# A change to a kernel

A Trainium2 kernel in raw Bass. Each change is traced through the code before it is run; then its result is given, and at the end why.

## The inputs

From the reference program:

~~~python
D_MODEL = 1024
BATCH = 1
SEQ = 512
DEPTH = 2
CTX_LEN = 256
GRID_W = 64
D_MIX = D_MODEL
W_ATTN = D_MIX // 4
W_FOURIER = D_MIX // 4
W_CONV = D_MIX // 4
W_POOL = D_MIX // 4
HEAD_DIM = 64
N_Q_HEADS = W_ATTN // HEAD_DIM
N_KV_HEADS = 2
Q_PER_KV = N_Q_HEADS // N_KV_HEADS
N_FOURIER_HEADS = 4
FOURIER_HEAD_DIM = W_FOURIER // N_FOURIER_HEADS
CONV_WIDTH = 31
POOL_WINDOWS = (2, 4, 8, 16)
POOL_GROUP = W_POOL // len(POOL_WINDOWS)
D_FF = -(-(8 * D_MODEL) // (3 * 256)) * 256
ROPE_THETA = 10000.0
Q_BLOCK = 128
EPS = 1e-6
ATTN_SCALE = HEAD_DIM ** -0.5
OFF_Q = 0
OFF_K = OFF_Q + N_Q_HEADS * HEAD_DIM
OFF_V = OFF_K + N_KV_HEADS * HEAD_DIM
OFF_F = OFF_V + N_KV_HEADS * HEAD_DIM
OFF_C = OFF_F + W_FOURIER
OFF_P = OFF_C + 2 * W_CONV
D_IN = OFF_P + W_POOL
RET_HEADS = 8
RET_DK = 64
RET_DV = 128
RET_CHUNK = 128
CONV_W = 1024
CONV_K = 3
MLA_HEADS = 8
MLA_NOPE = 128
MLA_ROPE = 64
MLA_DV = 128
Q_LORA = 384
KV_LORA = 256
ATTN_BLOCK = 128
ROPE_BASE = 10000.0
def setup_inputs(seed=0):
    out = dict(first_inputs(seed))
    for name, value in second_inputs(seed + 1).items():
        if name != "x":
            out[name + "_2"] = value
    return out
def setup_inputs(seed=0):
    import zlib
    import numpy as np
    out = dict(_drawn_inputs(seed))
    spreads = {}
    factors = {'g_norm1': 3.294,
     'q_norm_g': 8.0,
     'k_norm_g': 8.0,
     'conv_dw_b': 4.54,
     'conv_ln_g': 6.771,
     'conv_ln_b': 6.039,
     'pool_scale': 5.072,
     'post_norm_2': 3.716,
     'even_conv_b_2': 30.727,
     'ret_gn_2': 6.412,
     'q_a_norm_2': 8.0,
     'kv_a_norm_2': 4.925}
    for name, (base, spread) in spreads.items():
        noise = np.random.default_rng([zlib.crc32(name.encode()), seed]).standard_normal(out[name].shape)
        drawn = base * np.exp(spread * noise) if base else spread * noise
        out[name] = __import__('jax').numpy.asarray(drawn.astype(out[name].dtype))
    for name, factor in factors.items():
        out[name] = (out[name] * factor).astype(out[name].dtype)
    return out
~~~

## The kernel

This version passes the check below. Parts that the changes do not touch are left out, as marked.

~~~python
from contextlib import ExitStack
import numpy as np
import concourse.bass as bass
from concourse import mybir
F32 = mybir.dt.float32
F32R = mybir.dt.float32r
BF16 = mybir.dt.bfloat16
I32 = mybir.dt.int32
ALU = mybir.AluOpType
ACT = mybir.ActivationFunctionType
AX = mybir.AxisListType
P = 128
NX, NC = 512, 256
NT = NX + NC
# ... lines 15 to 19 left out
RING = 4
SBUF_END = 229312
CONV = 31
HALO = CONV // 2
# ... lines 24 to 27 left out
ACC_AT = [0, NX + 2 * HALO]
# ... lines 29 to 33 left out
        self.name, self.kc, self.n, self.j0, self.at = name, kc, n, j0, at
# ... lines 35 to 49 left out
GEMM = {g.name: g for g in GEMMS}
# ... lines 51 to 70 left out
    bank, rank, b, used = [], [], 1, [0, 0]
# ... lines 72 to 84 left out
BANK, RANK = bank_table()
# ... lines 86 to 117 left out
        before = mod_before(k)
# ... lines 119 to 133 left out
TWO_FIRST = ("win0", "fin00", "oin")
THIRD = {GEMM[name].j0 + 2: name for name in TWO_FIRST}
# ... lines 136 to 148 left out
ORDER = ring_order()
# ... lines 150 to 176 left out
def wait(eng, sem, value):
    if value > 0:
        eng.wait_ge(sem, value)
# ... lines 180 to 190 left out
def chunk_base(l, i):
    return (28 if l else 0) + sum(len(pieces(pair)) for pair in pairs1(l)[:i])
def sum_column(l, i, qb, a):
    return 8 * sum(e < i for e in pair_ends(l)) + 2 * (pairs1(l)[i][1] % NX // P + qb) + a
def pair_ends(l):
    return {3: (0, 0, NX), 4: (0, NX, NC), 8: (2, 0, NX), 9: (2, NX, NC)} if l == 0 else {3: (0, 0, NX), 7: (2, 0, NX)}
# ... lines 197 to 218 stand in the diff
    for i in range(len(pairs1(l)) + 1):
        order += [s for s in BETWEEN[l].get((i, "a"), []) if s[0] in ("wf", "pool", "pointwise")]
        if i - 1 in ends:
            order.append(("end", i - 1))
        for c in range(3):
            order += [s for s in BETWEEN[l].get((i, c), []) if s[0] in ("wf", "pool", "pointwise")]
    return {what: k for k, what in enumerate(order)}
units2 = [(hp, qb) for hp in range(4) for qb in (0, 3, 1, 2)]
PT_AT = (0, 512, 896, 1152)
# ... lines 228 to 232 left out
TURN_OF = (0, 2, 1, 3)
SQUARE_AT = (1, 4, 5, 6, 7, 0, 2, 3)
SPLIT_LOW = ("fin00", "win1", "fin10", "eqk")
OPS, _at = {}, 0
for _name, _n in (("win0", 8), ("mix0", mix_ops(0)), ("fin00", 8), ("win1", 8), ("mix1", mix_ops(1)),
                  ("fin10", 8), ("eqk", 8), ("eg", 8), ("econv", 8), ("oin", 8), ("latent", 5), ("attn", 8), ("end", 0)):
    OPS[_name] = _at
    _at += _n
def build_program(nc, d):
    stack = ExitStack()
    with stack:
# ... lines 244 to 247 left out
        def sb(name, width, dt=F32):
# ... lines 249 to 255 left out
        XL = sb("operand_lo", DC * NT, F32R)[:, :].rearrange("p (c t) -> p c t", c=DC)
# ... lines 257 to 276 left out
        ident, ones = co("ident"), co("ones")
# ... lines 278 to 292 left out
        wf = smallw[:, 0:512].rearrange("p (k m) -> p k m", k=2)
# ... lines 294 to 296 left out
        W = [sb(f"work{s}", NT) for s in range(8)]
# ... lines 298 to 303 left out
        dft = [at("dft_x", 1024, F32, scratch_lo + 2 * NT * 4), at("dft_c", 512, F32, scratch_hi + 2 * NT * 4)]
        folds = W[7][:, :].rearrange("p (a t) -> p a t", a=2)
        LN = (glu[:, 0, :], glu[:, 1, :], W[6], W[6])
# ... lines 307 to 398 left out
        def wlo_of(j):
# ... lines 400 to 403 left out
                return ahead[name][p][1]
            return third[THIRD[j]][1] if j in THIRD else wlo[j % 2]
        def ps(name, width):
            return stack.enter_context(nc.psum_tensor(name, [P, width], F32))
        F, S = ps("prod0", 1024), ps("prod1", 2048)
        G = [F, S[:, 0:1024]]
        M0, M1, MM = S[:, 1024:2048], ps("misc1", 512), ps("misc2", 512)
        UB4 = M0[:, 0:HN], M0[:, 512:512 + HN], M1[:, 0:HN], MM[:, 0:HN]
        def sem(name):
            return stack.enter_context(nc.semaphore(name))
        ring_landed = [sem(f"ring_landed{s}") for s in range(RING)]
        panel_done = sem("panel_done")
        bank_free = [sem("bank_free0"), sem("bank_free1")]
        mod_step, shift_used, c_ready, c_landed = sem("mod_step"), sem("shift_used"), sem("c_ready"), sem("c_landed")
# ... lines 418 to 431 left out
        sq_ready, sq_used, sd_ready, rs_ready = sem("sq_ready"), sem("sq_used"), sem("sd_ready"), sem("rs_ready")
        square_ready, square_added = sem("square_ready"), sem("square_added")
        t_ready, operand, operand_lo, odd_lo = sem("t_ready"), sem("operand"), sem("operand_lo"), sem("odd_lo")
# ... lines 435 to 444 left out
        pair_scores, pair_negmax, pair_exp, pair_turned, pair_copied, pair_weighed = (
            sem("pair_scores"), sem("pair_negmax"), sem("pair_exp"), sem("pair_turned"), sem("pair_copied"),
# ... lines 447 to 455 left out
        ln_sum, ln_centered, ln_scaled, ln_act, pool_ready = (
            sem("ln_sum"), sem("ln_centered"), sem("ln_scaled"), sem("ln_act"), sem("pool_ready"))
# ... lines 458 to 524 left out
        def _(sp):
            sp.dma_start(par[:, :], d["par"]).then_inc(par_landed, 16)
            for s in range(4):
                sp.dma_start(X[:, 2 * s:2 * s + 2, :], d["xt"][:, 2 * s:2 * s + 2, :]).then_inc(x_landed[s], 16)
            def slot(r):
                if r < RING:
                    return
                kind, i = ORDER[r - RING]
                if kind == "panel" and i in HALVED:
# ... lines 534 to 536 left out
                    sp.wait_ge(w_lo, 3 * u + 2 + odd)
                    sp.wait_ge(sum_lo, 4 * u + (1 if odd else 4))
                elif kind == "panel":
                    sp.wait_ge(lo_ready, NTH[i])
                else:
                    sp.wait_ge(mod_step, mods_done(i))
            def load_mod(k):
                r = PLACE["mod", k]
                slot(r)
                sp.dma_start(ring[r % RING][:, 0:DC * P], d["wmod"][k - MOD_PE]).then_inc(ring_landed[r % RING], 16)
            def load_panel(j):
                r, g = PLACE["panel", j], next(g for g in GEMMS if j < g.j0 + g.n)
                slot(r)
                sp.dma_start(ring[r % RING][:, 0:g.kc * P], d[f"w{g.kc}"][g.at + j - g.j0]).then_inc(ring_landed[r % RING], 16)
            def load_own_mod(k):
                own = (k - MOD_RING) % 4 if k < MOD_WOUT else MOD_AT[k - MOD_WOUT][1]
                if k > MOD_WOUT:
                    if mod_before(k) is not None:
                        sp.wait_ge(mod_step, mods_done(mod_before(k)))
                    if own == 5:
                        sp.wait_ge(sum_lo, 4 * UNITS)
                    elif own == 6 and k >= MOD_LATE:
                        sp.wait_ge(panel_done, NTH[GEMM["fin10"].j0 + 2])
                    elif own == 6:
                        q = next(q for q in range(4) if MOD_AT[k - MOD_WOUT][0] <= last(f"fout0{q}"))
                        sp.wait_ge(h_lo, CHUNKS[0, q] + QUARTER[q])
                    elif k == MOD_NEXT + 1:
                        sp.wait_ge(rope_done, 8)
                elif k == MOD_WOUT:
                    sp.wait_ge(rope_done, 4)
                elif k >= MOD_RING + 4:
                    sp.wait_ge(mod_step, mods_done(k - 4))
                sp.dma_start(modw[own][:, :], d["wmod"][k - MOD_PE]).then_inc(modw_landed[own], 16)
            def load_pair(c):
                if c > 5:
                    sp.wait_ge(shift_used, 2 * (c - 6) + 1)
                sp.dma_start(mod_pair[(0, 1, 2, 3, 4, 5, 0, 2)[c]][:, :], d["wpair"][c]).then_inc(pair_landed[c], 16)
            def swap(k, chunk, tile):
                wait(sp, rope_done, k - 1)
                step, by = (2, 1) if k < 8 else (1, 32)
                for half in range(2 if k < 8 else P // by):
                    to, of = half, half ^ 1
                    rows = (lambda h: slice(h, P, 2)) if k < 8 else (lambda h: slice(by * h, by * h + by))
                    sp.dma_start(tile[rows(to)], chunk[rows(of)]).then_inc(swapped[k % 2], 16)
            def swaps_after(j):
                for l in range(2):
                    for c in {12: (2,), 13: (3,), 14: (4, 5)}.get(j - GEMM[f"win{l}"].j0, ()):
                        sp.wait_ge(qk_normed, 4 * l + c - 1)
# ... lines 585 to 604 left out
            for kind, j in ORDER[2:]:
# ... lines 606 to 610 left out
                if j == 3:
                    sp.wait_ge(shift_used, 6)
                    sp.dma_start(silu_c[:, :], d["c"]).then_inc(c_landed, 16)
                for l in range(2):
                    if j == GEMM[f"wout{l}"].j0 + 1:
                        sp.wait_ge(panel_done, NTH[last(f"win{l}")])
                        sp.dma_start(dft[0][:, :], d["dftx"]).then_inc(dft_landed[0], 16)
# ... lines 618 to 624 stand in the diff
                    for k in range(2):
                        own += 1
                        load_own_mod(own)
                for k in MOD_LOADS.get(j, []):
                    load_own_mod(k)
            for b in range(NX // P):
                for h in range(2):
                    sp.wait_ge(token_out, 2 * b + h + 1)
                    sp.dma_start(d["out"][:, b, NX * h:NX * h + NX], token_resid(h, b)).then_inc(out_landed, 16)
            sp.wait_ge(out_landed, 16 * 2 * (NX // P))
        @block.gpsimd
        def _(pool):
            def odd_lows(name):
                width = NT if name == "fin00" else NX
                for c in range(1, DC, 2):
                    pool.wait_ge(operand, OPS[name] + c + 1)
# ... lines 641 to 656 left out
            def fold_blocks(l):
                u, done, q = PR[:, 0:2, :], FOLDS * l, 2 * P
                pool.wait_ge(bank_free[BANK[GEMM[f"win{l}"].j0 + 9]], RANK[GEMM[f"win{l}"].j0 + 9])
                pool.wait_ge(bank_free[BANK[GEMM[f"win{l}"].j0 + 10]], RANK[GEMM[f"win{l}"].j0 + 10])
# ... lines 661 to 687 left out
        def _(pe):
            n = dict(sq=0, inst=0, rope=0, turn=0, added=0, direct=0, spread=0, fy=0)
            def panel(name, p, high, low, width, first, stop, order=range(DC), ready=None, signal=None):
# ... lines 691 to 693 left out
                if first == 0:
                    pe.wait_ge(lo_ready, NTH[j])
                    wait(pe, bank_free[b], RANK[j] - 1)
# ... lines 697 to 710 left out
            def big(name, high, low, width, ready=0, after=None, hidden=None, begin=0, panels=None):
                g = GEMM[name]
                def first_ready(k):
# ... lines 714 to 717 left out
                    else:
                        wait(pe, operand_lo, ready + k + 1)
# ... lines 720 to 766 left out
            def sum_squares(nchunks, width, sq_tiles, by_head=False, total=None, out=None, gap=0):
                out = MM if out is None else out
                h, nb = (2, width // P) if by_head else (1, width // P)
                sel = co("half") if by_head else ones[:, 0:1]
                wait(pe, sd_ready, n["inst"])
                if total is not None:
                    n["added"] += DC - 1
                    pe.wait_ge(square_added, n["added"])
                for c in range(nchunks):
                    if total is None:
                        n["direct"] += 1
                        pe.wait_ge(sq_ready, n["direct"])
                    square = sq_tiles[n["sq"] % 2] if total is None else total
                    for tb in range(nb):
                        t = tb * P + (gap if tb > 3 else 0)
                        mm = pe.matmul(out[:, h * tb:h * tb + h], square[:, t:t + P], sel,
                                       start=(c == 0 and tb == 0), stop=(c == nchunks - 1 and tb == nb - 1),
                                       skip_group_check=True)
                    mm.then_inc(sq_used, 1)
                    n["sq"] += 1
                n["inst"] += 1
# ... lines 788 to 794 left out
                r = sq_tiles[2 + n["spread"] % 2]
# ... lines 796 to 841 left out
            def attention():
                def scores(i):
                    hp, qb = units2[i]
                    nk = P * (qb + 1)
                    wait(pe, exp_done, 2 * (i - 1))
                    for a in range(2):
                        pe.matmul(unit_bank(i, a)[:, 0:nk], QN[:, 2 * hp + a, P * qb:P * qb + P], KN[:, 2 * hp + a, 0:nk],
                                  start=True, stop=False)
                    for a in range(2):
                        part = slice(64 * a, 64 * a + 64)
                        mm = pe.matmul(unit_bank(i, a)[:, 0:nk], QR[part, 2 * hp + qb // 2, P * (qb % 2):P * (qb % 2) + P],
                                       kr[part, 0:nk], start=False, stop=True)
                    mm.then_inc(scores_ready, 1)
                def turn_probs(i):
                    for a in range(2):
                        pe.wait_ge(probs_ready, 2 * i + a + 1)
                        wait(pe, probsT_copied, 2 * (i - 1) + a + 1)
# ... lines 859 to 862 left out
                def weigh(hp):
                    for a in range(2):
                        pe.wait_ge(probsT_copied, 2 * (4 * hp + 3) + a + 1)
                        wait(pe, gated, 2 * (hp - 1) + a + 1 if hp else 0)
                        for kb in range(4):
                            mm = pe.matmul((M1, MM)[a][:, kb * P:NX], VO[:, kb, (2 * hp + a) * P:(2 * hp + a + 1) * P],
                                           dprobsT[a][:, PT_AT[kb]:PT_AT[kb] + NX - P * kb], start=(kb == 0), stop=(kb == 3))
                        mm.then_inc(pv_done, 1)
                def oout(q, blocks):
                    h, j = q // 4, GEMM["oout"].j0 + q
                    pe.wait_ge(lo_ready, NTH[j])
                    for b in blocks:
                        for i in range(2):
                            k = 2 * (q % 4) + i
                            pe.wait_ge(operand_lo, OPS["attn"] + k + 1)
# ... lines 878 to 906 left out
            def mixers(l):
                width, segs = tok(l)
                g, pairs, ends, order = GEMM[f"win{l}"], pairs1(l), pair_ends(l), mix_order(l)
                ops, before, nb, fb = OPS[f"mix{l}"], 10 * l, width // P, 6 * l
                def ended(i):
                    return 4 * l + sorted(ends).index(i) + 1
                reader = [(bank_free[0], RANK[g.j0 + 12])] * 2
                def claim(*banks):
                    for b in banks:
                        pe.wait_ge(*reader[b])
# ... lines 917 to 926 left out
                def between(i, c):
                    for step in BETWEEN[l].get((i, c), []):
                        kind = step[0]
                        if kind == "panel":
                            _, p, first, stop = step
                            panel(f"win{l}", p, xh, xl, win_width(l, p), first, stop)
                        elif kind == "ft":
                            tb = step[1]
# ... lines 935 to 938 left out
                            pe.wait_ge(folded, FOLDS * l + (4 if tb < 4 else 6))
# ... lines 940 to 950 left out
                        elif kind == "dft":
                            _, s, a = step
                            claim(a)
                            pe.wait_ge(ft_copied, fb + nb)
                            pe.wait_ge(dft_landed[s], 16 * (l + 1))
                            for i in range((4, 2)[s]):
                                tb, r = (4 + i, i) if s else (i, TURN_OF[i])
                                for q in range(2):
                                    mm = pe.matmul(F[:, 512 * a + r * P:512 * a + r * P + P],
                                                   ftok[:, tb * 512 + a * 256 + q * P:tb * 512 + a * 256 + (q + 1) * P],
                                                   dft[s][:, (2 * r + q) * P:(2 * r + q + 1) * P], start=(q == 0), stop=(q == 1))
                            mm.then_inc(dft_used, 1)
# ... lines 963 to 979 stand in the diff
                            o, r = 512 * step[1], LN[2 + n["spread"] % 2]
                            for tb in range(nb):
                                t = o + tb * P + (ACC_AT[1] - NX if tb > 3 else 0)
                                mm = pe.transpose(F[:, t:t + P], r[:, tb * P:(tb + 1) * P], ident)
                            mm.then_inc(rb_ready, 1)
                            n["spread"] += 1
                            for a in (0, 1) if l == 0 else (step[1],):
                                reader[a] = (ln_scaled, l + 1)
                        elif kind == "wf":
                            _, m, b = step
# ... lines 990 to 992 left out
                        elif kind == "pointwise":
                            _, m, b = step
# ... lines 995 to 997 left out
                        elif kind == "pool":
                            _, m, b = step
                            pe.wait_ge(pool_ready, 2 * (l + 1))
                            product(kind, m, b, lambda k: wpl[:, m, :], lambda k, s: pp[:, m, PP_AT[s]:PP_AT[s] + segs[s][1]], 1)
                def scores(i):
                    h, q0, nq, k0, nk = pairs[i]
                    wait(pe, pair_exp, 2 * (before + i))
                    for qb in range(nq):
                        for c0 in range(0, nk, NX):
                            cn = min(NX, nk - c0)
                            for a in range(2):
                                rows, o = slice(64 * a, 64 * a + 64), 1024 * a + nk * qb + c0
                                mm = pe.matmul(S[:, o:o + cn], PR[rows, 2 + h // 2, q0 + P * qb:q0 + P * qb + P],
                                               PR[rows, 4 + h // 2, k0 + c0:k0 + c0 + cn], start=True, stop=True)
                    mm.then_inc(pair_scores, 1)
                def turn_probs(i, c):
                    at = chunk_base(l, i) + c
                    qb, first = pieces(pairs[i])[c]
                    if c == 0:
# ... lines 1017 to 1022 stand in the diff
                        mm = pe.transpose(M1[:, q * P:(q + 1) * P], W[2 * (i % 2) + q % 2][:, t:t + P], ident)
                    mm.then_inc(pair_turned, 1)
                def weigh(i, c):
                    h, q0, nq, k0, nk = pairs[i]
                    at = chunk_base(l, i) + c
                    qb, first = pieces(pairs[i])[c]
                    pe.wait_ge(pair_copied, at + 1)
                    if c == 0 and i - 1 in ends:
                        pe.wait_ge(weighed_scaled, ended(i - 1))
                    for q in range(4):
                        kb, a, t = k0 // P + first + q // 2, q % 2, q0 % NX + P * qb
                        mm = pe.matmul(MM[64 * a:64 * a + 64, t:t + P],
                                       vtok[:, kb * P + 64 * (h // 2):kb * P + 64 * (h // 2) + 64],
                                       probs_t[at % 3][:, q * P:(q + 1) * P], start=(first == 0 and q < 2),
                                       stop=(first == nk // P - 2 and q > 1))
                    mm.then_inc(pair_weighed, 1)
                def turn_inverse(i):
                    pe.wait_ge(inverse_spread, ended(i))
                    pe.wait_ge(pair_copied, chunk_base(l, i + 1))
# ... lines 1042 to 1044 left out
                def wout(p, first, stop):
                    def ready(k):
                        if k in (0, 1):
                            pe.wait_ge(operand_lo, ops + mix_ops(l) - (0 if k else 2 - l))
                    if first == 0 and p == 0:
                        claim(0)
                    panel(f"wout{l}", p, xh, xl, width, first, stop, WOUT_ORDER, ready)
                freed(pe, g.j0 + 10)
                pe.wait_ge(rope_done, n["rope"])
                pe.wait_ge(turn_copied, n["turn"])
# ... lines 1055 to 1072 stand in the diff
                wout(1, 3, 8)
            def modulate(c):
                bank = (M1, MM)[c % 2]
                wait(pe, mod_read, c - 1)
                pe.wait_ge(pair_landed[c], 16)
# ... lines 1078 to 1089 left out
            def first_panels(p, k):
                panel("win0", p, xh, xl, NT, k, k + 1, ready=lambda k: pe.wait_ge(operand_lo, k + 1))
# ... lines 1092 to 1124 left out
            for l in range(2):
# ... lines 1126 to 1128 left out
                def qk_norm(p, l=l):
                    if 2 <= p - 3 <= 5:
                        sum_squares(1, win_width(l, p - 1), W, True)
                    if 2 <= p - 4 <= 5:
                        spread_roots(win_width(l, p - 2), W, lambda: wait(pe, qk_normed, 4 * l + p - 6))
# ... lines 1134 to 1155 left out
            def turn_value(name, j, half=None):
                freed(pe, j)
                turn(vfE[j % 2], NX // P, lambda: wait(pe, turn_copied, n["turn"] - (half is None)), half)
            def ret_scores_step(pair, step):
                if step == 0:
                    pe.wait_ge(rope_done, 8 + 2 * pair + 2)
                wait(pe, ret_masked, 3 * pair - (1 if step == 1 else 0) if step < 2 else 3 * pair + 1)
                if step == 1 and pair == 0:
                    pe.wait_ge(sd_ready, n["inst"])
# ... lines 1165 to 1171 left out
            def ret_weigh(h):
                pe.wait_ge(ret_masked, 3 * (h // 2) + 3)
                pe.wait_ge(turn_copied, 2 + h + 1)
                wait(pe, ret_copied, h)
# ... lines 1176 to 1223 left out
            def turn_resid(p):
# ... lines 1225 to 1227 left out
                if h == 0:
                    pe.wait_ge(operand_lo, OPS["latent"] + 5)
                    pe.wait_ge(rope_done, n["rope"])
                    pe.wait_ge(sd_ready, n["inst"])
# ... lines 1232 to 1267 left out
        def _(act):
            n = dict(sq=0, added=0, inst=0, mp=0, t=0, turn=0, fy=0)
            eps = co("eps")
            def high(j):
                if j < NPANEL and j not in HALVED:
                    w = KC_OF[j] * P
                    landed(act, ("panel", j))
                    nc.scalar.activation(whi_of(j)[:, 0:w], ring[PLACE["panel", j] % RING][:, 0:w], ACT.Copy).then_inc(hi_ready, 1)
            def stage(name, evac=None, after=None, norm_follows=False, panels=None):
                g = GEMM[name]
                for p in panels or range(g.n):
# ... lines 1279 to 1297 left out
                    elif norm_follows and p >= g.n - 2:
                        after(p)
                        if p == g.n - 2:
                            high(j + 2)
                    elif name == "oq" and p > 8:
                        if p == 9:
                            high(j + 2)
# ... lines 1305 to 1311 stand in the diff
            def shift_parts(name):
                act.wait_ge(factor_ready, AHEAD.index(name) + 1)
                nc.scalar.activation(XH[:, :, NX:NX + 2], shift_columns(name), ACT.Copy).then_inc(shift_high, 1)
            def plain_part(name, c):
                nc.scalar.activation(XH[:, c, 0:NX], X[:, c, 0:NX], ACT.Copy, scale=factor(name, c)).then_inc(plain_high, 1)
            def norm_behind(name, width):
# ... lines 1318 to 1321 left out
                act.wait_ge(rb_ready, n["inst"])
# ... lines 1323 to 1359 left out
            def halves(q):
# ... lines 1361 to 1368 left out
                for u in units_of(q):
                    i0 = 7 * (u - first)
                    for idx in range(7):
                        act.wait_ge(unit_done, 7 * u + idx + 1)
                        if idx == 0:
                            if u == first and q:
                                act.wait_ge(mod_step, mods_done(max(MOD_WOUT + m for m, (j, own) in enumerate(MOD_AT) if own == 6 and j < fout)))
                            wait(act, half_ready, 2 * u - 2)
                            nc.scalar.activation(P1t[u % 2][:, :], a, ACT.Copy).then_inc(unit_copied, 1)
                        elif idx == 2:
                            wait(act, h_lo, CHUNKS[0, q] + unit_chunk(q, u))
# ... lines 1380 to 1403 left out
            def rms(sources, width, Wt, ready):
                for c, src in enumerate(sources):
                    ready(c)
                    wait(act, sq_used, n["sq"] - 1)
                    nc.scalar.activation(Wt[n["sq"] % 2][:, 0:width], src, ACT.Square).then_inc(sq_ready, 1)
                    n["sq"] += 1
            def square(c, src, width, tile, total, ready):
# ... lines 1411 to 1416 left out
            def root(width, dim, heads=1, source=None, load=False):
                source = MM if source is None else source
                if load:
                    nc.scalar.activation(scrap[:, 0:1], eps, ACT.Sqrt)
                act.wait_ge(sq_used, n["sq"])
                wait(act, rs_ready, n["inst"] - 1)
                k, a = heads * width // P, 12 * (n["inst"] % 2)
                nc.scalar.activation(rootT[:, a:a + k], source[:, 0:k], ACT.Sqrt, bias=eps,
                                     scale=1.0 / dim).then_inc(sd_ready, 1)
                n["inst"] += 1
            def mod_copy(c):
                act.wait_ge(shift_used, c + 1)
                wait(act, mod_picked, c - 1)
                nc.scalar.activation(mod_rows[c % 2][:, :], (M1, MM)[c % 2][:, 0:256], ACT.Copy).then_inc(mod_copied, 1)
            def norm_mod(l, which, width):
# ... lines 1432 to 1444 left out
                for c in range(0, DC if name == "fin00" else 0, 2):
                    act.wait_ge(operand_lo, OPS[name] + c + 2)
# ... lines 1447 to 1483 left out
            def attention():
                def exps(i):
                    nk = P * (units2[i][1] + 1)
                    act.wait_ge(negmax_ready, i + 1)
                    for a in range(2):
                        wait(act, probsT_ready, 2 * (i - 2) + a + 1 if i > 1 else 0)
# ... lines 1490 to 1493 left out
                def copies(i):
                    hp, qb = units2[i]
                    for a in range(2):
# ... lines 1497 to 1499 left out
                        for kb in range(0, qb + 1, 2):
                            o, nb = PT_AT[kb] + P * (qb - kb), min(2, qb + 1 - kb)
# ... lines 1502 to 1528 left out
            def mixers(l, win_out):
                width, segs = tok(l)
                pairs, ends, nb, fb, before = pairs1(l), pair_ends(l), width // P, 6 * l, 10 * l
# ... lines 1532 to 1534 left out
                def between(i, c):
                    for step in BETWEEN[l].get((i, c), []):
                        kind = step[0]
                        if kind == "panel" and step[3] == DC:
                            stage(f"win{l}", win_out, panels=(step[1],))
                        elif kind == "ft":
                            tb = step[1]
                            act.wait_ge(ft_ready, fb + tb + 1)
                            nc.scalar.activation(ftok[:, tb * 512:(tb + 1) * 512], F[:, 512 * (tb % 2):512 * (tb % 2) + 512],
                                                 ACT.Copy).then_inc(ft_copied, 1)
                        elif kind == "dft":
                            _, s, a = step
                            t0, tn = segs[s]
                            n["fy"] += 1
                            act.wait_ge(dft_used, n["fy"])
                            nc.scalar.activation(PR[:, a, t0:t0 + tn].rearrange("p (m r) -> p m r", m=P),
                                                 F[:, 512 * a:512 * a + tn].rearrange("p (r m) -> p m r", m=P),
                                                 ACT.Copy).then_inc(fy_copied, 1)
# ... lines 1553 to 1560 stand in the diff
                                nc.scalar.activation(acc[:, a, 0:wide], acc[:, a, 0:wide], ACT.Silu, scale=pa(f"lng{l}")[:, a:a + 1],
                                                     bias=pa(f"lnb{l}")[:, a:a + 1]).then_inc(ln_act, 1)
                        elif kind in ("wf", "pointwise", "pool"):
                            _, m, b = step
                            k = {"wf": 2, "pointwise": 4, "pool": 6}[kind] + m
                            mix_out(F[:, 512 * b:512 * b + width], XH[:, k, 0:width],
                                    pa(f"psc{l}")[:, m:m + 1] if kind == "pool" else None)
                def exps(i):
                    _, _, nq, _, nk = pairs[i]
                    if i > 1:
                        act.wait_ge(pair_turned, chunk_base(l, i - 1))
# ... lines 1572 to 1584 left out
                def spread_inverse(i):
                    if i in ends:
                        k, at = ends[i][2] // 64, 8 * (ended(i) - 1 - 4 * l)
                        act.wait_ge(inverse_ready, ended(i))
                        nc.scalar.activation(shares[ended(i) % 2][:, 0:64 * k].rearrange("p (k f) -> p k f", k=k),
                                             inverse[:, at:at + k].unsqueeze(2).broadcast_to([P, k, 64]), ACT.Copy).then_inc(inverse_spread, 1)
                def copy_share(i):
                    if i in ends:
                        act.wait_ge(inverse_turned, ended(i))
                        nc.scalar.activation(shares[ended(i) % 2][:, 0:ends[i][2]], M1[:, 0:ends[i][2]],
# ... lines 1595 to 1600 stand in the diff
                        if c == len(pieces(pairs[i])) - 1:
                            spread_inverse(i)
                        act.wait_ge(pair_turned, at + 1)
                        wait(act, pair_weighed, at - 2)
                        nc.scalar.activation(probs_t[at % 3][:, :], M1[:, :], ACT.Copy).then_inc(pair_copied, 1)
                        if c == 0:
                            end(i - 1)
                        between(i, c)
# ... lines 1609 to 1624 left out
            for l in range(2):
# ... lines 1626 to 1685 left out
                for q in range(4):
                    g = GEMM[f"fin{l}{q}"]
                    def silu(p, src, free, g=g):
# ... lines 1689 to 1875 left out
        def _(dve):
# ... lines 1877 to 1895 left out
                nc.vector.tensor_copy(Wt[2 + n["inst"] % 2][:, 0:width].rearrange("p (k f) -> p k f", k=k),
                                      r.unsqueeze(2).broadcast_to([P, k, P // heads])).then_inc(rs_ready, 1)
# ... lines 1898 to 2129 left out
            def weight_sums(q, u):
                A11, _, A21, A22 = raw(q, u)
                landed(dve, ("panel", unit_panel(q, u)))
                landed(dve, ("panel", unit_panel(q, u) + 1))
                wait(dve, sum_lo, 4 * (u - 1) + 3)
# ... lines 2135 to 2138 left out
            def last_weight_sum(q, u):
                _, A12, _, _ = raw(q, u)
# ... lines 2141 to 2143 left out
            def sum_low(q, i):
                u, idx = units_of(q)[0] + i // 7, i % 7
                _, A12, A21, _ = raw(q, u)
# ... lines 2147 to 2150 left out
            def halves(q):
                a, b, c, d = UB4
                for u in units_of(q):
# ... lines 2154 to 2158 left out
                    def hidden(order, silu, value, gate, half):
                        dve.wait_ge(unit_silu, 2 * u + silu)
# ... lines 2161 to 2206 left out
            def attention():
# ... lines 2208 to 2226 left out
                def gate(hp):
                    for a in range(2):
                        h = 2 * hp + a
                        dve.wait_ge(pv_done, h + 1)
                        nc.vector.tensor_tensor(SG[:, h, :], (M1, MM)[a][:, 0:NX], SG[:, h, :], ALU.mult).then_inc(gated, 1)
# ... lines 2232 to 2246 left out
            def mixers(l, beside, behind):
                width, segs = tok(l)
                pairs, ends, before = pairs1(l), pair_ends(l), 10 * l
                wide = ACC_W if l == 0 else NX
                def between(i, c):
                    for step in BETWEEN[l].get((i, c), []):
                        kind = step[0]
                        if kind == "mean":
                            dve.wait_ge(ln_sum, l + 1)
                            for a in range(2):
# ... lines 2257 to 2263 stand in the diff
                            for a in range(2):
                                ins = nc.vector.tensor_tensor(acc[:, a, 0:wide], acc[:, a, 0:wide],
                                                              F[:, 512 * step[1]:512 * step[1] + wide], ALU.mult)
                            ins.then_inc(ln_scaled, 1)
                        elif kind in ("wf", "pointwise", "pool"):
                            _, m, b = step
                            k = {"wf": 2, "pointwise": 4, "pool": 6}[kind] + m
                            low_operand(XL[:, k, 0:width], F[:, 512 * b:512 * b + width], XH[:, k, 0:width],
                                        pa(f"psc{l}")[:, m:m + 1] if kind == "pool" else None)
                def tops(i):
                    _, _, nq, _, nk = pairs[i]
# ... lines 2275 to 2281 left out
                def invert_sums(i):
                    if i in ends:
                        at = 8 * (ended(i) - 1 - 4 * l)
                        dve.wait_ge(pair_exp, 2 * (before + i) + 2)
                        nc.vector.reciprocal(inverse[:, at:at + ends[i][2] // 64], sums[:, at:at + ends[i][2] // 64]).then_inc(inverse_ready, 1)
                def scale_weighed(i):
                    if i in ends:
                        share = shares[ended(i) % 2][:, 0:ends[i][2]]
                        dve.wait_ge(share_copied, ended(i))
                        dve.wait_ge(pair_weighed, chunk_base(l, i + 1))
                        nc.vector.tensor_tensor(share, MM[:, 0:ends[i][2]], share, ALU.mult).then_inc(weighed_scaled, 1)
                def end(i):
                    if i in ends:
                        h, q0, qn = ends[i]
                        dve.wait_ge(weighed_scaled, ended(i))
# ... lines 2297 to 2302 stand in the diff
                    between(i, "a")
                    scale_weighed(i - 1)
                    end(i - 1)
                    beside(i)
                    for c in range(3):
                        between(i, c)
# ... lines 2309 to 2315 left out
            for c in range(1, DC):
                dve.wait_ge(square_ready, c + 1)
                wait(dve, square_added, c - 1)
# ... lines 2319 to 2323 left out
            for l in range(2):
# ... lines 2325 to 2355 left out
                def conv_taps(stop, alone=(13, 10)[l]):
                    while n["tap"] < stop:
                        t = n["tap"] - alone
                        if t < 0:
                            conv_tap(0, n["tap"])
                        elif t < 2 * (CONV - alone):
                            conv_tap(t % 2, alone * (1 - t % 2) + t // 2)
                        else:
                            conv_tap(1, n["tap"] - CONV)
                        n["tap"] += 1
# ... lines 2366 to 2435 left out
                        ins = nc.vector.scalar_tensor_tensor(pp[:, c, a:a + tn], pB[:, a:a + tn], co("invw")[:, c:c + 1],
                                                             pp[:, c, a:a + tn], ALU.mult, ALU.subtract)
                    ins.then_inc(pool_ready, 1)
                def beside(i, l=l):
# ... lines 2440 to 2446 stand in the diff
                    if l == 0 and 2 <= i <= 8 and i != 3:
                        ring_mod(MOD_PE + 3 + i)
                    elif l == 1 and i < 7:
                        own_mod(MOD_NEXT + i)
# ... lines 2451 to 2480 left out
                for q in range(4):
# ... lines 2482 to 2484 left out
                    for p in range(g.n if l else PLAIN_FIRST if q == 0 else 0):
# ... lines 2486 to 2488 left out
                        if p % 2:
# ... lines 2490 to 2498 left out
                            else:
                                wait(dve, h_lo, e)
# ... lines 2501 to 2534 left out
            for pair in range(4):
                for step in range(3):
                    dve.wait_ge(ret_scores, 3 * pair + step + 1)
                    for a in range(2):
                        if step == 0:
                            dve.wait_ge(decay_landed[2 * (pair % 2) + a], 16 * (pair // 2 + 1))
                            wait(dve, ret_pv, 2 * pair - 1 + a)
# ... lines 2542 to 2552 left out
            for p in range(8):
# ... lines 2554 to 2558 left out
                if p > 1:
                    dve.wait_ge(operand_lo, n["op"] - 1)
# ... lines 2561 to 2705 left out
def constants():
# ... lines 2707 to 2714 left out
    win = np.array([2, 4, 8, 16])[np.stack([i // 64, 2 + i // 64], axis=1)]
# ... lines 2716 to 2788 left out
~~~

## The check

Each version is built for the chip and then run in the instruction-level simulator with its race detector on. The run must end, and the outputs must be finite and agree with the reference within bounds. A version can fail by a data race, a semaphore race, a deadlock, NaN or inf, wrong values, a read of memory that it has not written, or a refusal by the build. The simulator fills memory that was never written with NaN and refuses most reads of bytes that still belong to an earlier tile. The race detector takes semaphore waits and drains, with what follows from them, as order. Queue order serves between TensorE's matmuls and transposes, except in the row-tile case below; on another engine it does not order a compute instruction's write after an earlier compute instruction's read, whatever the distance. It also counts as data races, when nothing orders them, two engines on one PSUM bank and 32-partition quadrant, reads included; two matmuls from different row tiles of one tiling mode into one bank and quadrant; and two Pool instructions in which different Q7 cores both read or both write the same 16 partitions, the cores being counted from each operand's start partition. A wait on an engine's compute instruction covers its earlier compute instructions. Most reads of SBUF or PSUM bytes last written under another tensor's name are refused, padding included.

## Change 1, to the kernel above

~~~diff
--- before.py
+++ after.py
@@ -197,22 +197,24 @@
 BETWEEN = ({
     (0, "a"): [("panel", 12, 0, 5)], (0, 0): [("panel", 12, 5, 6)], (0, 1): [("panel", 12, 6, 7)], (0, 2): [("panel", 12, 7, 8)],
     (1, "a"): [("ft", 0), ("ft", 1), ("ft", 2), ("ft", 3)], (1, 0): [("ft", 4)], (1, 1): [("ft", 5)],
-    (2, "a"): [("dft", 0, 0)], (2, 1): [("dft", 0, 1)],
+    (2, "a"): [("dft", 0, 0)], (2, 0): [("weights",)], (2, 1): [("dft", 0, 1)],
     (3, "a"): [("dft", 1, 0)], (3, 1): [("dft", 1, 1)],
-    (4, 1): [("mean", 0)],
-    (5, "a"): [("square",)], (5, 0): [("wf", 0, 0)], (5, 2): [("sum", 0)],
-    (6, "a"): [("wf", 1, 0)], (6, 1): [("spread", 0)],
-    (7, "a"): [("silu",), ("pool", 0, 0)], (7, 1): [("pool", 1, 0)],
+    (4, "a"): [("pool", 0, 0)], (4, 1): [("mean", 0)],
+    (5, 0): [("square",), ("wf", 0, 0)],
+    (6, "r"): [("root",)], (6, "a"): [("sum", 0), ("pool", 1, 0), ("sum", 1)], (6, 1): [("spread", 0)],
+    (7, 1): [("silu",)], (7, 2): [("wf", 1, 0)],
     (8, "a"): [("pointwise", 0, 0)], (8, 1): [("pointwise", 1, 0)],
 }, {
     (0, "a"): [("panel", 12, 0, 5)], (0, 0): [("panel", 12, 5, 6)], (0, 1): [("panel", 12, 6, 7)], (0, 2): [("panel", 12, 7, 8)],
     (1, "a"): [("ft", 0), ("ft", 1)], (1, 0): [("ft", 2)], (1, 1): [("ft", 3)],
-    (2, "a"): [("dft", 0, 0)], (2, 1): [("dft", 0, 1)],
-    (3, 2): [("mean", 0)],
-    (4, "a"): [("square",), ("wf", 0, 1)], (4, 0): [("sum", 0)],
-    (5, "a"): [("wf", 1, 1)], (5, 0): [("spread", 0)], (5, 1): [("pool", 0, 1)],
-    (6, "a"): [("silu",), ("pool", 1, 1)], (6, 0): [("pointwise", 0, 0)], (6, 1): [("pointwise", 1, 1)],
+    (2, "a"): [("dft", 0, 0)], (2, 0): [("weights",)], (2, 1): [("dft", 0, 1)],
+    (3, 1): [("pool", 0, 1)], (3, 2): [("mean", 0)],
+    (4, 0): [("square",), ("wf", 0, 1)],
+    (5, "r"): [("root",)], (5, "a"): [("sum", 0), ("wf", 1, 1), ("sum", 1)], (5, 1): [("spread", 0)],
+    (6, 0): [("silu",)], (6, 1): [("pool", 1, 1)], (6, 2): [("pointwise", 0, 0)],
+    (7, "a"): [("pointwise", 1, 1)],
 })
+LAST_PARTS = ((0, 3, 5, 7), (0, 2, 4, 6, 7))
 WOUT_ORDER = (0, 2, 3, 4, 5, 6, 7, 1)
 def mix_order(l):
     order, ends = [], pair_ends(l)
@@ -618,7 +620,7 @@
                         if l == 0:
                             sp.dma_start(dft[1][:, :], d["dftc"]).then_inc(dft_landed[1], 16)
                 if j == GEMM["wout0"].j0 + 3:
-                    sp.wait_ge(operand_lo, OPS["mix0"] + mix_order(0)["pool", 1, 0] + 1)
+                    sp.wait_ge(operand_lo, OPS["mix0"] + mix_order(0)["wf", 1, 0] + 1)
                     for own in range(MOD_RING, MOD_RING + 4):
                         load_own_mod(own)
                 elif GEMM["wout0"].j0 + 3 < j < GEMM["wout0"].j0 + 8:
@@ -963,17 +965,27 @@
                             n["fy"] += 1
                             reader[a] = (fy_copied, n["fy"])
                         elif kind == "mean":
-                            claim(0, 1)
+                            claim(*(0, 1)[:2 - l])
                             pe.wait_ge(conv_tick, 2 * CONV * (l + 1))
                             for a in range(2):
                                 for t0, tn in ((0, NX), (NX, ACC_W - NX))[:2 - l]:
                                     mm = pe.matmul(F[:, t0:t0 + tn], ones, acc[:, a, t0:t0 + tn], start=(a == 0), stop=(a == 1))
                             mm.then_inc(ln_sum, 1)
-                            reader[0] = reader[1] = (ln_centered, l + 1)
+                            for b in (0, 1)[:2 - l]:
+                                reader[b] = (ln_centered, l + 1)
                         elif kind == "sum":
-                            claim(step[1])
-                            sum_squares(2, width, LN, out=F[:, 512 * step[1]:512 * step[1] + 8], gap=ACC_AT[1] - NX)
-                            reader[step[1]] = (sd_ready, n["inst"])
+                            _, a = step
+                            if a == 0:
+                                pe.wait_ge(pair_copied, chunk_base(l, i))
+                            n["direct"] += 1
+                            pe.wait_ge(sq_ready, n["direct"])
+                            for tb in range(nb):
+                                t = tb * P + (ACC_AT[1] - NX if tb > 3 else 0)
+                                mm = pe.matmul(M1[:, tb:tb + 1], LN[n["sq"] % 2][:, t:t + P], ones[:, 0:1],
+                                               start=(a == 0 and tb == 0), stop=(a == 1 and tb == nb - 1), skip_group_check=True)
+                            mm.then_inc(sq_used, 1)
+                            n["sq"] += 1
+                            n["inst"] += a
                         elif kind == "spread":
                             pe.wait_ge(rs_ready, n["spread"] + 1)
                             claim(*((0, 1) if l == 0 else (step[1],)))
@@ -1017,6 +1029,8 @@
                         pe.wait_ge(pair_exp, 2 * (before + i) + 2)
                     if c == 0 and i - 1 in ends:
                         pe.wait_ge(share_copied, ended(i - 1))
+                    if c == 0 and (i, "r") in BETWEEN[l]:
+                        pe.wait_ge(sd_ready, n["inst"])
                     wait(pe, pair_copied, at)
                     for q in range(4):
                         t = qb * pairs[i][4] + (first + q // 2) * P
@@ -1055,18 +1069,22 @@
                 scores(0)
                 for i in range(len(pairs)):
                     between(i, "a")
-                    if i + 1 < len(pairs):
+                    if i + 1 == len(pairs):
+                        wout(0, *LAST_PARTS[l][0:2])
+                    elif i - 1 in ends:
                         scores(i + 1)
-                    else:
-                        wout(0, 0, 7)
                     for c in range(len(pieces(pairs[i]))):
                         turn_probs(i, c)
+                        if c == 0 and i + 1 < len(pairs) and i - 1 not in ends:
+                            scores(i + 1)
                         if c:
                             weigh(i, c - 1)
                         between(i, c)
+                        if i + 1 == len(pairs):
+                            wout(0, *LAST_PARTS[l][c + 1:c + 3])
+                    weigh(i, c)
                     if i in ends:
                         turn_inverse(i)
-                    weigh(i, c)
                 pe.wait_ge(pair_exp, 2 * (before + len(pairs)))
                 wout(1, 0, 3)
                 wout(0, 7, 8)
@@ -1305,7 +1323,7 @@
                         high(j + 3)
                         after(p)
                     else:
-                        if j + 2 not in THIRD:
+                        if j + 2 not in THIRD and not (name[:3] == "win" and p == g.n - 1):
                             high(j + 2)
                         if after is not None:
                             after(p)
@@ -1553,8 +1571,10 @@
                         elif kind == "square":
                             act.wait_ge(ln_centered, l + 1)
                             rms([acc[:, a, 0:wide] for a in range(2)], wide, LN, lambda a: None)
-                        elif kind == "sum":
-                            root(width, 256, source=F[:, 512 * step[1]:512 * step[1] + 8])
+                        elif kind == "root":
+                            root(width, 256, source=M1)
+                        elif kind == "weights":
+                            high(GEMM[f"wout{l}"].j0 + 1)
                         elif kind == "silu":
                             act.wait_ge(ln_scaled, l + 1)
                             for a in range(2):
@@ -1595,6 +1615,7 @@
                                              ACT.Copy).then_inc(share_copied, 1)
                 exps(0)
                 for i in range(len(pairs)):
+                    between(i, "r")
                     between(i, "a")
                     for c in range(len(pieces(pairs[i]))):
                         at = chunk_base(l, i) + c
@@ -2257,7 +2278,7 @@
                                 ins = nc.vector.scalar_tensor_tensor(acc[:, a, 0:wide], F[:, 0:wide], -1.0 / 256, acc[:, a, 0:wide],
                                                                      ALU.mult, ALU.add)
                             ins.then_inc(ln_centered, 1)
-                        elif kind == "sum":
+                        elif kind == "root":
                             invert_roots(width, LN)
                         elif kind == "spread":
                             inverted(width)
@@ -2297,6 +2318,7 @@
                         low_operand(XL[:, h // 2, q0:q0 + qn], shares[ended(i) % 2][:, 0:qn], XH[:, h // 2, q0:q0 + qn])
                 tops(0)
                 for i in range(len(pairs)):
+                    between(i, "r")
                     invert_sums(i)
                     if i + 1 < len(pairs):
                         tops(i + 1)
@@ -2440,7 +2462,7 @@
                     for c, part in (((0, 0),), ((0, 1), (1, 0)), ((1, 1),))[i] if i < 3 else ():
                         pooling(c, part)
                     if i < 4:
-                        conv_taps(((49, 53, 58, 62), (54, 58, 62, 62))[l][i])
+                        conv_taps(((55, 57, 59, 62), (54, 58, 62, 62))[l][i])
                     if l == 0 and i == 4:
                         ring_mod(MOD_PE + 6)
                 def behind(i, l=l):
~~~

### Trace

1. Hunks in order.
- `BETWEEN`, `LAST_PARTS`: steps move; new keys `(i, "r")`; new kinds `root`, `weights`; `sum` is split in two.
- sp: the own-mod wait moves from pool 1 to wf 1 on `operand_lo`.
- PE `mean`: in layer 1 it claims bank 0 only. PE `sum`: writes `M1[:, 0:nb]` instead of F; uses `sq_ready`, `sq_used`.
- PE `turn_probs`: new `sd_ready` wait. PE loop: `scores(i+1)` moves, wout 0 is cut up, the last `weigh` precedes `turn_inverse`.
- ACT: win's last `high` moves to `weights`; `root` reads M1; "r" calls are added.
- DVE: `invert_roots` under `root`; "r" call; layer 0 tap counts.

2. Pair counts. `chunk_base` gives layer 0 28 pieces, and `before = 10 * l` with ends 3, 4, 8, 9 gives ten pairs: eight of three pieces, and pairs 4 and 9 of two, 8*3+2*2 = 28. Layer 1 has eight pairs, last 7, of three pieces. Steps at c = 2 sit on pairs 0, 7 (layer 0) and 0, 3, 6 (layer 1), none on a two-piece pair. `LAST_PARTS[0]` gives 0-3, 3-5, 5-7; layer 1 gives 0-2, 2-4, 4-6, 6-7. Both end at 7, where `wout(0, 7, 8)` continues.

3. Is M1 free when `sum` writes it? At a = 0 PE waits `pair_copied, chunk_base(l, i)`, every ACT copy from M1 through pair i-1. M1's other user there is `turn_inverse`/`copy_share`, for i-1 in ends. Root pairs are 6 (i-1 = 5) and 5 (i-1 = 4): neither is an end, and earlier shares are covered by `share_copied` in a previous `turn_probs`. No bank conflict with ACT arises.

4. Are the sums right across the intervening product? The only start is a = 0, tb = 0. As the Trainium skill's PSUM page states, that clears the whole bank's written bits, so columns tb 1 to 5 overwrite at a = 0 and add at a = 1. The product between them targets F, another bank, so the M1 bits stay. `root(width, 256, source=M1)` reads k = 6 or 4 columns, exactly those written.

5. Is M1 overwritten before root reads it? `turn_probs(6, 0)` has `pe.wait_ge(sd_ready, n["inst"])`, and `n["inst"] += a` has counted the group once, as ACT's root does. That closes it.

6. Could square, sum and root deadlock? ACT at (5,0) runs both squares: the second waits `sq_used` for n-1, meaning earlier groups only, so no sum is needed yet. At "r" of 6 ACT waits for both sums. PE reaches them after `pair_copied` through pair 5, which ACT has issued. Between them, pool 1 claims the bank that wf 0 used; its ACT and DVE readers are at (5,0), before their "r" of 6. DVE at "r" waits `sd_ready` only, beside counts already met or its own. Layer 1: squares at (4,0), root at 5, wf 1 claims bank 1 from wf 0 at (4,0). No cycle. Tiles `LN[n%2]` match on PE and ACT; `direct` advances once per sum.

7. Does delaying `scores(i+1)` block DVE? DVE runs `tops(i+1)` before `between(i, "a")`. PE issues those scores after `turn_probs(i, 0)`, which needs exps(i), the previous ACT copies and perhaps root, none of which needs tops(i+1). After an end, scores still come first. PE steps at (i,"a") must not wait for DVE work at (i,"a"): (4,a) pool claims dft's ACT copies; (6,a) is step 6; (8,a) pointwise claims wf 1 of (7,2) and needs silu of (7,1). Layer 1's `wout(0, 0, 2)` waits for pointwise 1 at (7,a), but pair 7 has no following tops. It closes.

8. F banks. Layer 0: pool 0, mean, wf 0, pool 1, spread, wf 1, pointwise 0 and 1, each after its predecessor's reader; spread claims both. Layer 1 mean writes F[:, 0:512] only, so dropping bank 1 is consistent; pool 0 and wf 0, wf 1 use bank 1 while mean and spread hold bank 0. Spread at (5,1) claims `ln_centered`.

9. Do `operand_lo` indices still match? `mix_order` walks "a", end(i-1), c, as DVE does; "r" holds no product. Layer 0's last two are end 8 and end 9, matching `2 - l`; layer 1's last is end 7, after pointwise 1 at (7,a). sp's new wait on wf 1 (7,2) follows pool 1 (6,a) in DVE order, so it implies both. Like the old one at (7,1) it falls after `beside(7)`, so no ring_mod of that pair moves behind it.

10. Last `weigh` before `turn_inverse`: `weigh` waits `pair_copied`, which ACT issues after `spread_inverse` and before it can need `inverse_turned`. DVE's scaling waits both. Sound.

11. `weights`: the skipped `high(j + 2)` for win's last panel 12 names panel wout.j0+1, and the new call names the same, at (2,0), with no other `high` printed between. Does the low of that panel still come in time when ACT makes its high at (2,0)? The lines of the low weights are left out; nothing printed contradicts it.

12. Taps 55, 57, 59, 62 still finish in `beside(3)`, before mean at (4,1). Mean waits `conv_tick`. With 13 alone, both channels already alternated at 49, so 55 reads nothing new in kind.

13. Pool outputs in chunks 6 and 7 come earlier, except layer 1's chunk 7; `pool_ready` guards the reads. The dft tables are last read at (3,1) and (2,1), before pool 0 in PE order. Other aliasing of these chunks is unprinted.

14. No printed line yields a fault. The riskiest new access is the sum in M1, closed by `pair_copied` before and `sd_ready` after. The remaining doubt is the delayed `high` against unseen order, which would hang. The forecast is a pass.

Verdict before the run: it passes the check (chance of passing: 75 in 100).

### Result

The version passed the check. It also gave the right result on a Trainium2 chip.

## Why change 1 passed

A near version failed with a data race:

~~~text
PsumBankConflict: PSUM bank conflict (core 0): Activation READ(prod1) and the earlier PE WRITE(prod1) both use PSUM bank 3, partitions 0-31, and nothing orders them: the earlier instruction is PE instruction #1023 and engine Activation is only synchronized with PE instructions through #1013.
Prior Instruction I-3052 :  PE Matmult out=[dt.float32@prod1_set+773:[[2048, 128], [1, 1]]] in=[dt.float32@con_61_set+128:[[424, 128], [1, 1]], dt.float32@glu_71_set+670:[[1656, 128], [1, 128]]] start_tensor_calc=False stop_tensor_calc=True tile_size=(128, 128) tile_position=(0, 0)  update:S[sq_used]++1
[cut]
~~~

From that version to this one (the hunks that bear on the fault; 3 others are left out):

~~~diff
--- before.py
+++ after.py
@@ -201,6 +201,6 @@
     (3, "a"): [("dft", 1, 0)], (3, 1): [("dft", 1, 1)],
     (4, "a"): [("pool", 0, 0)], (4, 1): [("mean", 0)],
-    (5, 0): [("square",), ("wf", 0, 0)], (5, 1): [("sum", 0)], (5, 2): [("sum", 1)],
-    (6, "a"): [("pool", 1, 0)], (6, 0): [("root",)], (6, 1): [("spread", 0)],
+    (5, 0): [("square",), ("wf", 0, 0)],
+    (6, "r"): [("root",)], (6, "a"): [("sum", 0), ("pool", 1, 0), ("sum", 1)], (6, 1): [("spread", 0)],
     (7, 1): [("silu",)], (7, 2): [("wf", 1, 0)],
     (8, "a"): [("pointwise", 0, 0)], (8, 1): [("pointwise", 1, 0)],
@@ -411,5 +411,4 @@
         G = [F, S[:, 0:1024]]
         M0, M1, MM = S[:, 1024:2048], ps("misc1", 512), ps("misc2", 512)
-        LN_SUMS = S[:, NT:NT + 8]
         UB4 = M0[:, 0:HN], M0[:, 512:512 + HN], M1[:, 0:HN], MM[:, 0:HN]
         def sem(name):
@@ -977,10 +976,11 @@
                         elif kind == "sum":
                             _, a = step
-                            wait(pe, sd_ready, n["inst"])
+                            if a == 0:
+                                pe.wait_ge(pair_copied, chunk_base(l, i))
                             n["direct"] += 1
                             pe.wait_ge(sq_ready, n["direct"])
                             for tb in range(nb):
                                 t = tb * P + (ACC_AT[1] - NX if tb > 3 else 0)
-                                mm = pe.matmul(LN_SUMS[:, tb:tb + 1], LN[n["sq"] % 2][:, t:t + P], ones[:, 0:1],
+                                mm = pe.matmul(M1[:, tb:tb + 1], LN[n["sq"] % 2][:, t:t + P], ones[:, 0:1],
                                                start=(a == 0 and tb == 0), stop=(a == 1 and tb == nb - 1), skip_group_check=True)
                             mm.then_inc(sq_used, 1)
@@ -1030,4 +1030,6 @@
                     if c == 0 and i - 1 in ends:
                         pe.wait_ge(share_copied, ended(i - 1))
+                    if c == 0 and (i, "r") in BETWEEN[l]:
+                        pe.wait_ge(sd_ready, n["inst"])
                     wait(pe, pair_copied, at)
                     for q in range(4):
@@ -1571,5 +1573,5 @@
                             rms([acc[:, a, 0:wide] for a in range(2)], wide, LN, lambda a: None)
                         elif kind == "root":
-                            root(width, 256, source=LN_SUMS)
+                            root(width, 256, source=M1)
                         elif kind == "weights":
                             high(GEMM[f"wout{l}"].j0 + 1)
@@ -1614,4 +1616,5 @@
                 exps(0)
                 for i in range(len(pairs)):
+                    between(i, "r")
                     between(i, "a")
                     for c in range(len(pieces(pairs[i]))):
~~~

The sums could most easily break in the bank they share with ACT's reads. The near version put them in `LN_SUMS = S[:, NT:NT + 8]`. Its message names a matmul at prod1+773, that is 768 + 5: column tb = 5, and stop=True makes it a = 1. That column lies in S columns 512 to 1023, where `scores` also writes `S[:, o:o + cn]`. The sums came at (5, 1) and (5, 2), after `scores(6)`. The ACT reader is not named. It is likely `exps(6)`: it is ordered only by a PE signal older than #1023, while `root` waits for `sq_used`. Disjoint columns do not help: the check and the Trainium skill's PSUM page both count bank and quadrant.

The passing version writes `M1[:, tb:tb + 1]`. `pe.wait_ge(pair_copied, chunk_base(l, i))` puts every earlier ACT probability copy out of M1 before the first sum. `root(width, 256, source=M1)` waits for the sums through `sq_used`, and ACT reaches it at "r", before its next copies. `pe.wait_ge(sd_ready, n["inst"])` in `turn_probs` then keeps the next transposes out of M1 until root has read. M1 thus passes from PE to ACT and back, each way by a semaphore.

The trace in hindsight. One reason is wrong. The last sentence of step 9 argues from `beside(7)`, but the diff's last context line `def behind(i, l=l):` puts `ring_mod(MOD_PE + 3 + i)` for pairs 2 and 4 to 8 in `behind`, and `beside` has a `ring_mod` only at i == 4. Where `behind` is called is left out, so that step does not show the order it claims; the pass shows no harm from it. Steps 3 and 5 decided it: `pair_copied` closes the reads before the sums, `sd_ready` the transposes after root. Step 3 also checked that pairs 5 (layer 0) and 4 (layer 1) are not ends, which holds against {3, 4, 8, 9} and {3, 7}. Step 4's columns recount to 6 and 4.

Step 2's piece counts rest on `pieces` and `pairs1`, left out, though 8*3 + 2*2 = 28 agrees with `chunk_base`. Step 6's "DVE at "r" waits `sd_ready` only" and step 11 rest on left-out lines. The pass and the chip's right result settle the doubt of step 11, a hang from the delayed `high`, and of step 13, other aliasing, for this run.

To carry over. When a small PSUM result moves into a bank that another engine reads, find a semaphore for both sides, the reads before the write and the reuse after the read. Compare by bank and quadrant, since disjoint columns still collide.
